# A change to a kernel

A Trainium2 kernel in Tile. Each change is traced through the code before it is run; then its result is given, and at the end why.

## The inputs

From the reference program:

~~~python
D_MODEL = 1024
BATCH = 1
SEQ = 512
DEPTH = 1
F_WIDTH = D_MODEL
F_GROUPS = 4
F_GROUP_DIM = F_WIDTH // F_GROUPS
M_WIDTH = 2 * D_MODEL
M_HEADS = 4
M_HEAD_DIM = M_WIDTH // M_HEADS
QKV_BLOCK = 4
CONV_K = 5
CHUNK = 128
N_BRANCHES = 2
EPS = 1e-6
IN_COLS = 2 * F_WIDTH + 3 * M_WIDTH + N_BRANCHES * D_MODEL
kernel_name = "hybrid_fnet_mlstm_gated_block"
_drawn_inputs = setup_inputs
def setup_inputs(seed: int = 0) -> dict:
    key = jax.random.key(seed)
    ks = jax.random.split(key, 24)
    def nrm(k, shape, scale):
        return jax.random.normal(k, shape, jnp.float32) * scale
    gate_in = 3 * M_WIDTH
    f_bias = jnp.broadcast_to(jnp.linspace(3.0, 6.0, M_HEADS, dtype=jnp.float32), (DEPTH, M_HEADS))
    nb = M_WIDTH // QKV_BLOCK
    return {
        "x": nrm(ks[0], (BATCH, SEQ, D_MODEL), 1.0),
        "norm_w": 1.0 + nrm(ks[1], (DEPTH, D_MODEL), 0.02),
        "w_in": nrm(ks[2], (DEPTH, D_MODEL, IN_COLS), D_MODEL ** -0.5),
        "w_fourier": nrm(ks[3], (DEPTH, F_WIDTH, D_MODEL), F_WIDTH ** -0.5),
        "conv_w": nrm(ks[4], (DEPTH, CONV_K, M_WIDTH), CONV_K ** -0.5),
        "conv_b": nrm(ks[5], (DEPTH, M_WIDTH), 0.02),
        "w_q": nrm(ks[6], (DEPTH, nb, QKV_BLOCK, QKV_BLOCK), QKV_BLOCK ** -0.5),
        "w_k": nrm(ks[7], (DEPTH, nb, QKV_BLOCK, QKV_BLOCK), QKV_BLOCK ** -0.5),
        "w_v": nrm(ks[8], (DEPTH, nb, QKV_BLOCK, QKV_BLOCK), QKV_BLOCK ** -0.5),
        "w_igate_fwd": nrm(ks[9], (DEPTH, gate_in, M_HEADS), 0.1 * gate_in ** -0.5),
        "b_igate_fwd": nrm(ks[10], (DEPTH, M_HEADS), 0.1),
        "w_fgate_fwd": nrm(ks[11], (DEPTH, gate_in, M_HEADS), 0.1 * gate_in ** -0.5),
        "b_fgate_fwd": f_bias + nrm(ks[12], (DEPTH, M_HEADS), 0.01),
        "w_igate_bwd": nrm(ks[13], (DEPTH, gate_in, M_HEADS), 0.1 * gate_in ** -0.5),
        "b_igate_bwd": nrm(ks[14], (DEPTH, M_HEADS), 0.1),
        "w_fgate_bwd": nrm(ks[15], (DEPTH, gate_in, M_HEADS), 0.1 * gate_in ** -0.5),
        "b_fgate_bwd": f_bias + nrm(ks[16], (DEPTH, M_HEADS), 0.01),
        "hnorm_w": 1.0 + nrm(ks[17], (DEPTH, M_WIDTH), 0.02),
        "skip_w": 1.0 + nrm(ks[18], (DEPTH, M_WIDTH), 0.02),
        "w_mlstm": nrm(ks[19], (DEPTH, M_WIDTH, D_MODEL), M_WIDTH ** -0.5),
        "w_out": nrm(ks[20], (DEPTH, D_MODEL, D_MODEL), D_MODEL ** -0.5),
        "final_norm_w": 1.0 + nrm(ks[21], (D_MODEL,), 0.02),
    }
def setup_inputs(seed=0):
    import zlib
    import numpy as np
    out = dict(_drawn_inputs(seed))
    spreads = {}
    factors = {'norm_w': 3.095,
     'conv_b': 3.349,
     'w_igate_fwd': 3.915,
     'b_igate_fwd': 64.0,
     'w_fgate_fwd': 8.0,
     'w_igate_bwd': 3.878,
     'b_igate_bwd': 26.019,
     'w_fgate_bwd': 8.0,
     'hnorm_w': 53.285,
     'skip_w': 25.273,
     'final_norm_w': 7.58}
    for name, (base, spread) in spreads.items():
        noise = np.random.default_rng([zlib.crc32(name.encode()), seed]).standard_normal(out[name].shape)
        drawn = base * np.exp(spread * noise) if base else spread * noise
        out[name] = __import__('jax').numpy.asarray(drawn.astype(out[name].dtype))
    for name, factor in factors.items():
        out[name] = (out[name] * factor).astype(out[name].dtype)
    return out
~~~

## The kernel

This version passes the check below. Parts that the changes do not touch are left out, as marked.

~~~python
from contextlib import ExitStack
import concourse.bass as bass
import concourse.tile as tile
from concourse import mybir
from concourse._compat import with_exitstack
F32 = mybir.dt.float32
F32R = mybir.dt.float32r
AF = mybir.ActivationFunctionType
ALU = mybir.AluOpType
AX = mybir.AxisListType
S = 512
D = 1024
P = 128
NH = 4
EPS = 1e-6
NRAW = 3
NWARM = 10
FROM_PSUM = 8
Z_FIRST = 2
Z_EARLY = 3
Z_FILL = 1
O_POOL = (0, 1, 2, 3)
Z_POOL = (0, 1)
CONV0 = 3
CLAG = 5
GP0 = 3
FOLD_AT = 3
XML0 = 2
GLAG = 4
def XML_ENG(gp, ve, i):
    return gp if i >= XML0 else ve
UNORM = 4
V_NW, V_CB, V_CW, V_HN, V_SK = 0, 8, 24, 104, 120
V_WQ, V_WV, V_WK, V_WKR, V_END = 136, 200, 264, 328, 584
C_ID, C_MASK, C_BSEL, C_SEL, C_END = 0, 128, 160, 168, 296
F_CC, F_ST, F_ROW, F_END = 0, 514, 1026, 1155
@with_exitstack
def hybrid_block(ctx: ExitStack, tc, xT, xn, units, vecs, gates, gbias, consts, dft, fnw, out):
    nc = tc.nc
    te, ve, se, gp = nc.tensor, nc.vector, nc.scalar, nc.gpsimd
    top = ctx.enter_context(tc.tile_pool(name="top", bufs=1))
    ps = ctx.enter_context(tc.tile_pool(name="ps", bufs=4, space=bass.MemoryType.PSUM))
    count = [0]
    def tl(tag, shape, dtype=F32, bufs=1):
        count[0] += 1
        return top.tile(shape, dtype, tag=tag, name=f"{tag}_{count[0]}", bufs=bufs)
    def bank(tag, cols=512, rows=P):
        count[0] += 1
        return ps.tile([rows, cols], F32, tag=tag, name=f"{tag}_{count[0]}", bufs=4)
    def t2k(dtype=F32, cols=S):
        return tl("t2k", [P, cols], dtype, bufs=3)
    def hi_of(dst, src, scale=1.0):
        se.activation(dst, src, AF.Copy, scale=scale)
    def lo_of(eng, dst, src, hi):
        eng.tensor_tensor(out=dst, in0=src, in1=hi.bitcast(F32), op=ALU.subtract)
    def mm3(acc, wh, wl, xh, xl, start, stop):
        te.matmul(acc, wh, xh, start=start, stop=False)
        te.matmul(acc, wh, xl, start=False, stop=False)
        te.matmul(acc, wl, xh, start=False, stop=stop)
    nunits = units.shape[0]
    raws, split = {}, {}
    state = {"raw": 0, "split": 0, "next": 0}
    def fetch():
        i = state["raw"]
        if i < nunits:
            raws[i] = tl("raw", [P, 1024], bufs=NRAW)
            nc.sync.dma_start(raws[i], units[i])
            state["raw"] += 1
    def raw_unit(i):
        while state["raw"] <= i:
            fetch()
        return raws.pop(i)
    def prepare(eng=None):
        i = state["split"]
        if i < nunits - 8:
            r = raw_unit(i)
            hi = tl("whi", [P, 1024], F32R, bufs=2)
            lo = tl("wlo", [P, 1024], F32R, bufs=2)
            hi_of(hi, r)
            lo_of(eng or ve, lo, r, hi)
            split[i] = (hi, lo)
            state["split"] += 1
            fetch()
    def unit(eng=None, ahead=1):
        i = state["next"]
        while state["split"] < min(i + 1 + ahead, nunits - 8):
            prepare(eng)
        state["next"] += 1
        return split.pop(i)
    ones = tl("ones", [P, P])
# ... lines 91 to 96 left out
    for n in range(NWARM):
        te.matmul(junk[:, 0:P], ones, ones, start=True, stop=True)
    vc = tl("vecs", [P, V_WKR])
    def col(o):
        return vc[:, o : o + 1]
    xt2 = [tl(t, [P, 2, S]) for t in ("so0", "so1", "sz0", "sz1")]
    xt = [xt2[k // 2][:, k % 2, :] for k in range(8)]
    nc.sync.dma_start(vc[:, 0:8], vecs[:, 0:8])
    nc.sync.dma_start(xt[0], xT[0])
    raws[0] = tl("raw", [P, 1024], bufs=NRAW)
    state["raw"] = state["split"] = 1
    split[0] = (tl("whi", [P, 1024], F32R, bufs=2), tl("wlo", [P, 1024], F32R, bufs=2))
    for n in range(2):
        hs = slice(n * S, (n + 1) * S)
        nc.sync.dma_start(raws[0][:, hs], units[0][:, hs])
        hi_of(split[0][0][:, hs], raws[0][:, hs])
        lo_of(ve, split[0][1][:, hs], raws[0][:, hs], split[0][0][:, hs])
    for k in range(1, 8):
        nc.sync.dma_start(xt[k], xT[k])
    fetch()
    nc.sync.dma_start(vc[:, 8:V_WKR], vecs[:, 8:V_WKR])
    wkr = tl("a_col", [P, 16, 4, 4])
    nc.sync.dma_start(wkr, vecs[:, V_WKR:V_END].rearrange("p (i c d) -> p i c d", i=16, c=4))
    ident_c = tl("consts", [P, C_END])
    nc.sync.dma_start(ident_c, consts)
    ident = ident_c[:, C_ID : C_ID + P]
    mask = ident_c[:, C_MASK : C_MASK + 32]
    grep = {}
    for n, t in enumerate(("sa5", "sb5", "sa6", "sb6", "sa7", "sb7")):
        j, half = n // 2, n % 2
        grep[j, half] = tl(t, [P, 8, 16, 4])
        nc.sync.dma_start(grep[j, half], gates[:, j, 8 * half : 8 * half + 8].rearrange("p i (g d) -> p i g d", d=4))
    fetch()
    h_hi = [tl(f"hhi{k}", [P, 2, S], F32R) for k in range(4)]
    h_lo = [tl(f"hlo{k}", [P, 2, S], F32R) for k in range(4)]
    def hv(t, k):
        return t[k // 2][:, k % 2, :]
    def wview(name):
        return vc[:, name : name + 64].rearrange("p (i d) -> p i d", i=16)
    xw_hi = [tl(f"sa{8 + k}", [P, S], F32R) for k in range(8)]
    xw_lo = [tl(f"sb{8 + k}", [P, S], F32R) for k in range(8)]
    for k in range(8):
        hi_of(xw_hi[k], xt[k], scale=col(V_NW + k))
        ve.scalar_tensor_tensor(out=xw_lo[k], in0=xt[k], scalar=col(V_NW + k), in1=xw_hi[k].bitcast(F32),
                                op0=ALU.mult, op1=ALU.subtract)
    sqs = []
    for g in range(2):
        part = []
        for k in range(4):
            sq = tl(f"{('sa', 'sb')[g]}{k}", [P, S])
            if g == 0:
                gp.tensor_tensor(out=sq, in0=xt[k], in1=xt[k], op=ALU.mult)
            else:
                se.activation(sq, xt[4 + k], AF.Square)
            part.append(sq)
        for k in range(1, 4):
            (gp, ve)[g].tensor_tensor(out=part[0], in0=part[0], in1=part[k], op=ALU.add)
        sqs.append(part[0])
    w_gate = [tl(f"wf{j}", [P, 16, 32], F32R) for j in range(2)]
    m4 = tl("m4", [P, 16, 4])
    prod = tl("em_r", [P, 16, 4, 4])
    ve.tensor_tensor(out=prod, in0=wkr, in1=wview(V_WQ).unsqueeze(2).to_broadcast([P, 16, 4, 4]), op=ALU.mult)
    ve.tensor_reduce(out=m4, in_=prod, axis=AX.X, op=ALU.add)
    ve.tensor_scalar(out=m4, in0=m4, scalar1=float(512.0 ** -0.5), scalar2=None, op0=ALU.mult)
    def fold_gates():
        folds = [tl("sa4", [P, 2, 16, 16]), tl("sb4", [P, 1, 16, 16])]
        for j, off in enumerate((V_WQ, V_WK, V_WV)):
            dst = folds[j // 2][:, j % 2]
            for half in range(2):
                hs = slice(8 * half, 8 * half + 8)
                g = grep[j, half]
                gp.tensor_tensor(out=g, in0=g, in1=wview(off)[:, hs].unsqueeze(2).to_broadcast([P, 8, 16, 4]), op=ALU.mult)
                ve.tensor_reduce(out=dst[:, hs, :], in_=g, axis=AX.X, op=ALU.add)
        f = folds[0]
        ve.tensor_tensor(out=f[:, 0], in0=f[:, 0], in1=f[:, 1], op=ALU.add)
        for j in range(2):
            src = folds[j][:, 0]
            se.activation(w_gate[j][:, :, 0:16], src, AF.Copy)
            ve.tensor_tensor(out=w_gate[j][:, :, 16:32], in0=src, in1=w_gate[j][:, :, 0:16].bitcast(F32), op=ALU.subtract)
    gate_ps = bank("wk", rows=32)
    pending = []
    xm, xc = {}, {}
    def gate_mm(item, last):
        i, ops = item
        n = 0
        for j, (h, l) in enumerate(ops):
            for r in (h, l):
                te.matmul(gate_ps, w_gate[j][:, i, :], r, start=i == 0 and n == 0, stop=last and n == 3)
                n += 1
    rb = tl("vblk", [P, S])
    def norm_rows():
        ssq = bank("wk", cols=4)
        for b in range(4):
            for g in range(2):
                te.matmul(ssq[:, b : b + 1], sqs[g][:, b * P : (b + 1) * P], ones[:, 0:1], start=g == 0, stop=g == 1)
        rc = tl("rc", [P, 4])
        ve.tensor_scalar(out=rc, in0=ssq, scalar1=1.0 / D, scalar2=EPS, op0=ALU.mult, op1=ALU.add)
        gp.tensor_tensor(out=rc, in0=rc, in1=mhalf[:, 0:1].to_broadcast([P, 4]), op=ALU.pow)
        diag = tl("sa1", [P, 4, P])
        ve.tensor_tensor(out=diag, in0=ident.unsqueeze(1).to_broadcast([P, 4, P]),
                         in1=rc.unsqueeze(2).to_broadcast([P, 4, P]), op=ALU.mult)
        rbp = bank("wk")
        te.matmul(rbp, ones, diag.rearrange("p b c -> p (b c)"), start=True, stop=True)
        se.activation(rb, rbp, AF.Copy)
    def norm_h(ks):
        for k in ks:
            t = xt[k]
            gp.tensor_tensor(out=t, in0=t, in1=rb, op=ALU.mult)
            hi_of(hv(h_hi, k), t, scale=col(V_NW + k))
            ve.scalar_tensor_tensor(out=hv(h_lo, k), in0=t, scalar=col(V_NW + k), in1=hv(h_hi, k).bitcast(F32),
                                    op0=ALU.mult, op1=ALU.subtract)
    slots = ["phi", "plo", "vhi", "vlo"]
    def conv(i, src):
        cv = t2k()
        cw = [col(V_CW + 5 * i + k) for k in range(5)]
        se.activation(cv, src, AF.Identity, scale=cw[2], bias=col(V_CB + i))
        for k, o, s in ((0, slice(2, 512), slice(0, 510)), (1, slice(1, 512), slice(0, 511)),
                        (3, slice(0, 511), slice(1, 512)), (4, slice(0, 510), slice(2, 512))):
            ve.scalar_tensor_tensor(out=cv[:, o], in0=src[:, s], scalar=cw[k], in1=cv[:, o], op0=ALU.mult, op1=ALU.add)
        if i % 6 < 4:
            xmh, xml, xch, xcl = (tl(f"{slots[i % 6]}{n}", [P, S], F32R) for n in range(4))
        else:
            pr = [tl(f"{('so', 'sz')[i % 6 - 4]}{n}", [P, 2, S], F32R) for n in range(2)]
            xmh, xml, xch, xcl = pr[0][:, 0, :], pr[0][:, 1, :], pr[1][:, 0, :], pr[1][:, 1, :]
        hi_of(xmh, src)
        lo_of(XML_ENG(gp, ve, i), xml, xm[i], xmh)
        xc[i] = tl(f"sb{i}", [P, S])
        se.activation(xc[i], cv, AF.Silu)
        hi_of(xch, xc[i])
        lo_of(ve, xcl, xc[i], xch)
        pending.append((i, ((xch, xcl), (xmh, xml))))
    def proj(eng=None):
        wh, wl = unit(eng)
        acc = bank("acc")
        for k in range(8):
            ks = slice(k * P, (k + 1) * P)
            mm3(acc, wh[:, ks], wl[:, ks], hv(h_hi, k), hv(h_lo, k), k == 0, k == 7)
        return acc
    sz = []
    def z_unit(d):
        if not sz:
            z2 = [tl(f"sz{n}", [P, 2, S]) for n in range(2)]
            sz.extend(z2[n // 2][:, n % 2, :] for n in range(4))
        acc = proj(gp if d in Z_POOL else ve)
        se.activation(sz[d], acc, AF.Silu)
    late = []
    for i in range(16):
        wh, wl = unit(eng=gp if i >= GP0 else ve)
        acc = bank("acc")
        for k in range(8):
            ks = slice(k * P, (k + 1) * P)
            xh, xl = (xw_hi[k], xw_lo[k]) if i < UNORM else (hv(h_hi, k), hv(h_lo, k))
            mm3(acc, wh[:, ks], wl[:, ks], xh, xl, k == 0, k == 7)
        if i == 0:
            norm_rows()
        xm[i] = tl(f"sa{i}", [P, S])
        if i < UNORM:
            ve.tensor_tensor(out=xm[i], in0=acc, in1=rb, op=ALU.mult)
        else:
            se.activation(xm[i], acc, AF.Copy)
        if i in (1, 2):
            norm_h(range(4 * i - 4, 4 * i))
        if i == FOLD_AT:
            fold_gates()
        late.append((i, xm[i] if i < FROM_PSUM else acc))
        if i >= CONV0 and late:
            conv(*late.pop(0))
        while len(late) > CLAG:
            conv(*late.pop(0))
        if i >= FROM_PSUM - 1:
            while late:
                conv(*late.pop(0))
        while len(pending) > (GLAG if i < FROM_PSUM else 2):
            gate_mm(pending.pop(0), False)
    for d in range(Z_FIRST):
        z_unit(d)
    while pending:
        item = pending.pop(0)
        gate_mm(item, not pending)
    a_col = tl("a_col", [P, 4, 64])
    em_r = tl("em_r", [P, S], F32R)
    mx_r = tl("mx_r", [P, S], F32R)
    bsel = tl("bsel", [P, 8], F32R)
# ... lines 280 to 294 left out
        se.activation(e, e, AF.Exp, scale=-1.0)
        ve.tensor_scalar(out=u, in0=e, scalar1=1.0, scalar2=None, op0=ALU.add)
        ve.scalar_tensor_tensor(out=w, in0=u, scalar=-1.0, in1=e, op0=ALU.add, op1=ALU.subtract)
        se.activation(u, u, AF.Ln)
        ve.scalar_tensor_tensor(out=w, in0=z, scalar=0.0, in1=w, op0=ALU.min, op1=ALU.add)
        ve.tensor_tensor(out=w, in0=w, in1=u, op=ALU.subtract)
        fc = e
        ve.tensor_tensor_scan(out=fc, data0=ones[0:64, 0:1].to_broadcast([64, S]), data1=w, initial=0.0,
                              op0=ALU.mult, op1=ALU.add)
        a, mx = u, z
        ve.tensor_tensor(out=a, in0=ig, in1=fc, op=ALU.subtract)
        ve.tensor_tensor_scan(out=mx, data0=a, data1=a, initial=0.0, op0=ALU.max, op1=ALU.max)
        ve.tensor_tensor(out=fc, in0=fc, in1=mx, op=ALU.add)
        an, mxn, mn = s5, s0, s4
        for dst, srct in ((an, a), (mxn, mx), (mn, fc)):
            ve.tensor_copy(dst[0:32, :], srct[0:32, :])
            ve.tensor_copy(dst[32:64, ::-1], srct[32:64, :])
        for dst, srct in ((mx_r, mxn), (em_r, mn)):
# ... lines 313 to 316 left out
    def gate_cols(an):
        tp = bank("acc", cols=256)
        for b in range(4):
            te.transpose(tp[:, b * 64 : (b + 1) * 64], an[:, b * P : (b + 1) * P], ident[0:64, 0:64])
        ve.tensor_copy(a_col.rearrange("p b r -> p (b r)"), tp)
    ones_r = tl("ones_r", [P, 1], F32R)
    se.activation(ones_r, ones[:, 0:1], AF.Copy)
    u_hi, u_lo = {}, {}
    rows = gate_chain()
    for h in range(NH):
        c0 = 4 * h
        mb = tl("t2k", [P, 4, 32, 4], bufs=3)
        vb = tl("vblk", [P, 4, 32, 4])
        mh = tl("mhi", [P, 4, P], F32R)
        ml = tl("mlo", [P, 4, P], F32R)
        mk = mask.unsqueeze(1).unsqueeze(3).to_broadcast([P, 4, 32, 4])
        gp.tensor_tensor(out=mb, in0=m4[:, c0 : c0 + 4, :].unsqueeze(2).to_broadcast([P, 4, 32, 4]), in1=mk, op=ALU.mult)
        gp.tensor_tensor(out=vb, in0=wview(V_WV)[:, c0 : c0 + 4, :].unsqueeze(2).to_broadcast([P, 4, 32, 4]), in1=mk, op=ALU.mult)
        mbf = mb.rearrange("p i n c -> p i (n c)")
        vbf = vb.rearrange("p i n c -> p i (n c)")
        hi_of(mh, mbf)
        lo_of(ve, ml, mbf, mh)
        xh, xl, qh, ql = [], [], [], []
        for d in range(4):
            a_, b_ = tl(f"phi{d}", [P, S], F32R), tl(f"plo{d}", [P, S], F32R)
            hi_of(a_, xc[c0 + d])
            lo_of(ve, b_, xc[c0 + d], a_)
            xh.append(a_)
            xl.append(b_)
        for d in range(4):
            acc = bank("wk")
            mm3(acc, mh[:, d, :], ml[:, d, :], xh[d], xl[d], True, True)
            a_, b_ = tl(f"vhi{d}", [P, S], F32R), tl(f"vlo{d}", [P, S], F32R)
            hi_of(a_, acc)
            lo_of(ve, b_, acc, a_)
            qh.append(a_)
            ql.append(b_)
        def decay():
            ws = [tl(f"wf{b}", [P, 640]) for b in range(4)]
            for dr in range(2):
                bc = bank("acc")
                te.matmul(bc, bsel[:, 4 * dr + h : 4 * dr + h + 1].to_broadcast([P, P]), mx_r, start=True, stop=True)
                for b in range(4):
                    n = (b + 1) * P
                    o, s = (slice(n, 640), slice(b * P, S)) if dr == 0 else (slice(0, n), slice(0, n))
                    r = 32 * dr + h
                    se.activation(ws[b][:, o], bc[:, s], AF.Exp, scale=-1.0, bias=a_col[:, b, r : r + 1])
            for b in range(4):
                n = (b + 1) * P
                blk = ws[b][:, n : n + P]
                gp.affine_select(out=blk, in_=blk, compare_op=ALU.is_ge, fill=0.0, base=0,
                                 pattern=[[1, P]], channel_multiplier=-1)
                blk = ws[b][:, n - P : n]
                gp.affine_select(out=blk, in_=blk, compare_op=ALU.is_ge, fill=0.0, base=0,
                                 pattern=[[-1, P]], channel_multiplier=1)
            return ws
# ... lines 373 to 388 left out
        ops = [bank("acc") for _ in range(4)]
        def o_unit(n):
            wh, wl = unit(eng=gp if n in O_POOL else ve)
            for k2 in range(2):
                k = 2 * n + k2
                for t in range(4):
                    ts = slice(t * P, (t + 1) * P)
                    ks = slice(k2 * S, (k2 + 1) * S)
                    te.matmul(ops[t], hv(h_hi, k)[:, ts], wh[:, ks], start=k == 0, stop=False)
                    te.matmul(ops[t], hv(h_hi, k)[:, ts], wl[:, ks], start=False, stop=False)
                    te.matmul(ops[t], hv(h_lo, k)[:, ts], wh[:, ks], start=False, stop=k == 7)
        o_unit(0)
        so2 = [tl(f"so{n}", [P, 2, S]) for n in range(2)]
        so = [so2[t // 2][:, t % 2, :] for t in range(4)]
        def o_gate():
            for t in range(4):
                se.activation(so[t], ops[t], AF.Sigmoid)
        for b in range(4):
            n = (b + 1) * P
            ve.tensor_tensor(out=ws[b][:, 0:n], in0=sps[b][:, 0:n], in1=ws[b][:, 0:n], op=ALU.mult)
            ve.tensor_tensor(out=ws[b][:, n:640], in0=sps[b][:, n - P : S], in1=ws[b][:, n:640], op=ALU.mult)
        sf, sb_ = t2k(), t2k()
        for eng, acc, first, rest, off in ((ve, sf, 0, (1, 2, 3), P), (gp, sb_, 3, (2, 1, 0), 0)):
            for b in rest:
# ... lines 413 to 415 left out
                if b == rest[0]:
# ... lines 417 to 419 left out
                    eng.tensor_copy(acc[:, keep], ws[first][:, keepw])
                    fr = slice(2 * P, 640) if off else slice(0, n)
                    eng.tensor_tensor(out=acc[:, rng], in0=ws[first][:, fr], in1=ws[b][:, wr], op=ALU.add)
                else:
                    eng.tensor_tensor(out=acc[:, rng], in0=acc[:, rng], in1=ws[b][:, wr], op=ALU.add)
        o_unit(1)
        rs = []
        for dr, acc in enumerate((sf, sb_)):
            em = tl(("mhi", "mlo")[dr], [P, S])
            bc = bank("wk")
            te.matmul(bc, bsel[:, 4 * dr + h : 4 * dr + h + 1].to_broadcast([P, P]), em_r, start=True, stop=True)
            se.activation(em, bc, AF.Exp, scale=-1.0)
            sh, sl = tl(f"vhi{3 - dr}", [P, S], F32R), tl(f"vlo{3 - dr}", [P, S], F32R)
            hi_of(sh, acc)
            lo_of(ve, sl, acc, sh)
            den = bank("wk")
            for part, rr in enumerate((sh, sl)):
                te.matmul(den, ones_r[:, 0:1].to_broadcast([P, P]), rr, start=part == 0, stop=part == 1)
            r = t2k()
            se.activation(r, den, AF.Abs)
            ve.tensor_tensor(out=r, in0=r, in1=em, op=ALU.max)
            ve.reciprocal(out=r, in_=r)
            rs.append(r)
        o_unit(2)
        whi, wlo = [], []
        for b in range(4):
            n = (b + 1) * P
            ve.tensor_tensor(out=ws[b][:, n:640], in0=rs[0][:, n - P : S], in1=ws[b][:, n:640], op=ALU.mult)
            ve.tensor_tensor(out=ws[b][:, 0:n], in0=rs[1][:, 0:n], in1=ws[b][:, 0:n], op=ALU.mult)
            ve.tensor_tensor(out=ws[b][:, n - P : n], in0=ws[b][:, n - P : n], in1=ws[b][:, n : n + P], op=ALU.add)
# ... lines 450 to 487 left out
        for d in range(4):
# ... lines 489 to 495 left out
            u_hi[c] = tl(f"sa{c}", [P, S], F32R)
            u_lo[c] = tl(f"sb{c}", [P, S], F32R)
            hi_of(u_hi[c], uu)
            lo_of(ve, u_lo[c], uu, u_hi[c])
    mg = []
    for j in range(8):
        acc = proj()
        t = tl(f"{('vhi', 'vlo')[j // 4]}{j % 4}", [P, S])
        se.activation(t, acc, AF.Sigmoid)
        mg.append(t)
    for j in range(8):
        acc = bank("acc")
        for half in range(2):
            wh, wl = unit()
            for k in range(8):
                c = 8 * half + k
                ks = slice(k * P, (k + 1) * P)
                mm3(acc, wh[:, ks], wl[:, ks], u_hi[c], u_lo[c], c == 0, c == 15)
        ve.tensor_tensor(out=mg[j], in0=acc, in1=mg[j], op=ALU.mult)
# ... lines 515 to 524 left out
    def stage1(g, xf):
        lv = tl(f"so{g % 2}", [P, 2, 2, 256])
        xe, xo = lv[:, 0], lv[:, 1]
        fe = tl(f"phi{g % 2}", [P, 2, 257])
        fo = tl(f"plo{g % 2}", [P, 2, 256])
        fwd, rev = xf[:, :, 1:256], xf[:, :, 511:256:-1]
        ve.tensor_tensor(out=xe[:, :, 1:256], in0=fwd, in1=rev, op=ALU.add)
        ve.tensor_tensor(out=xo[:, :, 1:256], in0=fwd, in1=rev, op=ALU.subtract)
        x0, xmid = xf[:, :, 0:1], xf[:, :, 256:257]
        gp.tensor_tensor(out=fe[:, :, 0:1], in0=x0, in1=xmid, op=ALU.add)
        gp.tensor_tensor(out=fe[:, :, 129:130], in0=x0, in1=xmid, op=ALU.subtract)
        gp.memset(fo[:, :, 0:1], 0.0)
        ve.tensor_tensor(out=fe[:, :, 1:128], in0=xe[:, :, 1:128], in1=xe[:, :, 255:128:-1], op=ALU.add)
        ve.tensor_tensor(out=fe[:, :, 130:257], in0=xe[:, :, 1:128], in1=xe[:, :, 255:128:-1], op=ALU.subtract)
        ve.tensor_tensor(out=fo[:, :, 1:128], in0=xo[:, :, 1:128], in1=xo[:, :, 255:128:-1], op=ALU.subtract)
        ve.tensor_tensor(out=fo[:, :, 128:255], in0=xo[:, :, 1:128], in1=xo[:, :, 255:128:-1], op=ALU.add)
        ve.tensor_copy(fe[:, :, 128:129], xe[:, :, 128:129])
        ve.tensor_copy(fo[:, :, 255:256], xo[:, :, 128:129])
        uv = tl(f"phi{2 + g % 2}", [P, 514])
        ul = tl("ul", [1, 129], bufs=2)
        p1 = bank("wk")
        for n, o in enumerate((0, 129)):
            for c in range(2):
                te.matmul(p1[:, 129 * n : 129 * n + 129], fe[:, c, o : o + P], d_ch[:, c, 0:129], start=c == 0, stop=c == 1)
        se.activation(uv[:, 0:258], p1[:, 0:258], AF.Copy)
        p2 = bank("wk")
        for n in range(2):
            for c in range(2):
                te.matmul(p2[:, P * n : P * n + P], fo[:, c, P * n : P * n + P], d_ch[:, c, 129:257], start=c == 0, stop=c == 1)
        for c in range(2):
            te.matmul(p2[0:1, 256:385], fe[:, c, 128:129], d_ch[:, c, 0:129], start=c == 0, stop=c == 1)
        se.activation(uv[:, 258:514], p2[:, 0:256], AF.Copy)
        ve.tensor_copy(ul, p2[0:1, 256:385])
        for n in range(2):
            gp.tensor_copy(mid[:, n, 32 * g : 32 * g + 1], uv[:, 129 * n + 128 : 129 * n + 129])
        gp.tensor_copy(mid_l[:, 32 * g : 32 * g + 1], ul[:, 128:129])
        return uv, ul
    ys = {}
    ev, od = d_pos[:, 0:129], d_pos[:, 129:257]
    def stage2(g, uv, ul):
        ab = bank("wk")
        te.matmul(ab[:, 0:257:2], uv[:, 0:128], ev, start=True, stop=False)
        te.matmul(ab[:, 0:257:2], ul[:, 0:128], d_row, start=False, stop=True)
        te.matmul(ab[:, 1:256:2], uv[:, 129:257], od, start=True, stop=True)
        te.matmul(ab[:, 258:511:2], uv[:, 258:386], d_pos[:, 257:384], start=True, stop=True)
        te.matmul(ab[:, 257:512:2], uv[:, 386:514], d_pos[:, 384:512], start=True, stop=True)
        bsb = tl(("mhi", "mlo")[g % 2], [P, 255])
        se.activation(bsb, ab[:, 257:512], AF.Copy)
        for n, (o1, o2) in enumerate(((ALU.subtract, ALU.add), (ALU.add, ALU.subtract))):
            y = tl(f"sa{2 * g + n}", [P, S])
            ve.tensor_tensor(out=y[:, 1:256], in0=ab[:, 1:256], in1=bsb, op=o1)
            ve.tensor_tensor(out=y[:, 511:256:-1], in0=ab[:, 1:256], in1=bsb, op=o2)
            ve.tensor_copy(y[:, 0:257:256], ab[:, 0:257:256])
            ys[2 * g + n] = y
# ... lines 579 to 589 left out
    for g in range(4):
        xf = tl(f"sz{g % 2}", [P, 2, S])
        for n in range(2):
            acc = proj()
            se.activation(xf[:, n, :], acc, AF.Copy)
        xfs[g] = xf
        if g > 0:
            uvs[g - 1] = stage1(g - 1, xfs.pop(g - 1))
        if g > 1:
            stage2(g - 2, *uvs.pop(g - 2))
    f_hi, f_lo = {}, {}
    for n, j in enumerate((0, 2, 4, 6, 1, 3, 5, 7)):
        acc = proj()
        s_ = t2k()
        se.activation(s_, acc, AF.Silu)
        if n == 0:
            uvs[3] = stage1(3, xfs.pop(3))
        if n == 1:
            stage2(2, *uvs.pop(2))
        if n == 2:
            stage2(3, *uvs.pop(3))
            middle()
        y = ys.pop(j)
        ve.tensor_tensor(out=y, in0=y, in1=s_, op=ALU.mult)
# ... lines 614 to 617 left out
    m_hi, m_lo = [], []
    fn = tl("sz0", [P, D])
    nc.sync.dma_start(fn, fnw)
    for j in range(8):
        acc = proj()
        ga = t2k()
        se.activation(ga, acc, AF.Sigmoid)
        wh, wl = unit()
        acc = bank("acc")
        for k in range(8):
            ks = slice(k * P, (k + 1) * P)
            mm3(acc, wh[:, ks], wl[:, ks], f_hi[k], f_lo[k], k == 0, k == 7)
        ve.tensor_tensor(out=ga, in0=acc, in1=ga, op=ALU.mult)
        ve.tensor_tensor(out=ga, in0=ga, in1=mg[j], op=ALU.add)
# ... lines 632 to 662 left out
        for half in range(2):
# ... lines 664 to 667 left out
        ts = slice(t * P, (t + 1) * P)
        zs = []
        for half in range(2):
# ... lines 671 to 684 left out
        gp.tensor_tensor(out=r, in0=ss[:, 0:1], in1=ss[:, 1:2], op=ALU.add)
        gp.tensor_scalar(out=r, in0=r, scalar1=1.0 / D, scalar2=EPS, op0=ALU.mult, op1=ALU.add)
        gp.tensor_tensor(out=r, in0=r, in1=mhalf, op=ALU.pow)
        se.activation(zs[0], zs[0], AF.Copy, scale=r)
        ve.tensor_scalar(out=zs[1], in0=zs[1], scalar1=r, scalar2=None, op0=ALU.mult)
        for half in range(2):
            nc.sync.dma_start(out[ts, half * S : (half + 1) * S], zs[half])
def _layouts(inputs):
    import numpy as np
    w_in = np.asarray(inputs["w_in"])[0]
    def cols(c0, n=128, perm=None):
        idx = np.arange(c0, c0 + n) if perm is None else perm
        return w_in[:, idx].reshape(8, 128, n).transpose(1, 0, 2).reshape(128, 8 * n)
    def moving(w, c0):
        return [w[2 * i * 128 : (2 * i + 2) * 128, c0 : c0 + 512].reshape(2, 128, 512).transpose(1, 0, 2).reshape(128, 1024)
                for i in range(4)]
    fperm = []
    for g in range(4):
        fperm.append(256 * g + np.arange(128))
        fperm.append(256 * g + np.concatenate([[128], np.arange(255, 128, -1)]))
    us = [cols(2048 + 128 * i) for i in range(16)]
    for h in range(4):
        z = [cols(4096 + 512 * h + 128 * d) for d in range(4)]
        early = Z_EARLY if h == 0 else 0
        us += z[:early] + moving(w_in, 6144 + 512 * h) + z[early:]
    us += [cols(9216 + 128 * j) for j in range(8)]
    wm = np.asarray(inputs["w_mlstm"])[0]
    for j in range(8):
        for half in range(2):
            us.append(wm[1024 * half : 1024 * half + 1024, 128 * j : 128 * j + 128]
                      .reshape(8, 128, 128).transpose(1, 0, 2).reshape(128, 1024))
# ... lines 716 to 723 left out
    units = np.stack(us)
    x = np.asarray(inputs["x"])[0]
    xT = x.T.reshape(8, 128, 512)
    def per_ch(v):
        return np.asarray(v).reshape(-1, 128).T
    def blk(w):
        return np.asarray(w)[0].reshape(16, 128, 4).transpose(1, 0, 2).reshape(128, 64)
# ... lines 731 to 735 left out
    gates = np.stack([np.repeat(gw[2048 * j : 2048 * j + 2048].reshape(512, 4, 16).transpose(0, 2, 1).reshape(512, 64), 4, axis=0).reshape(16, 128, 64).transpose(1, 0, 2)
                      for j in range(3)], axis=1)
# ... lines 738 to 744 left out
    for dr in range(2):
# ... lines 746 to 766 left out
def kernel(**inputs):
# ... lines 768 to 771 left out
    arrays, args = {}, []
    for name, a in _layouts(inputs):
        a = np.ascontiguousarray(a)
        arrays[f"in_{name}_dram"] = a
        args.append(nc.dram_tensor(f"in_{name}_dram", a.shape, mybir.dt.from_np(a.dtype), kind="ExternalInput").ap())
    args.append(nc.dram_tensor("out_0_dram", (S, D), F32, kind="ExternalOutput").ap())
# ... lines 778 to 782 left out
~~~

## The check

Each version is built for the chip and then run in the instruction-level simulator with its race detector on. The run must end, and the outputs must be finite and agree with the reference within bounds. A version can fail by a data race, a semaphore race, a deadlock, NaN or inf, wrong values, a read of memory that it has not written, or a refusal by the build. The simulator fills memory that was never written with NaN and refuses most reads of bytes that still belong to an earlier tile. Tile gives a tile its slot at its first write; tiles of one tag take their slots in the order in which the code first writes them, while other ready work may be reordered; a deadlock over slots is found when the kernel is built.

## Change 1, to the kernel above

~~~diff
--- before.py
+++ after.py
@@ -15,21 +15,34 @@
 EPS = 1e-6
 NRAW = 3
 NWARM = 10
-FROM_PSUM = 8
-Z_FIRST = 2
-Z_EARLY = 3
+FROM_PSUM = 12
+SQ_ACT = 8
+Z_FIRST = 3
+Z_EARLY = 4
 Z_FILL = 1
-O_POOL = (0, 1, 2, 3)
-Z_POOL = (0, 1)
-CONV0 = 3
-CLAG = 5
-GP0 = 3
-FOLD_AT = 3
-XML0 = 2
-GLAG = 4
+O_POOL = ()
+Z_POOL = ()
+CONV0 = 2
+CLAG = 2
+GP0 = 99
+FOLD_AT = 7
+SSQ_AT = (2, 4)
+RB_AT = (3, 2)
+LOAD_AT = 3
+Z_AT = ()
+ZS = 1
+NU0 = 2
+PARTS = 2
+XML0 = 99
+GLAG = 2
 def XML_ENG(gp, ve, i):
     return gp if i >= XML0 else ve
+def SQ_ADD(gp, ve):
+    return (gp if SQ_POOL else ve, ve)
 UNORM = 4
+SQ_POOL = 0
+FOLD_DVE = 0
+HN_DVE = ()
 V_NW, V_CB, V_CW, V_HN, V_SK = 0, 8, 24, 104, 120
 V_WQ, V_WV, V_WK, V_WKR, V_END = 136, 200, 264, 328, 584
 C_ID, C_MASK, C_BSEL, C_SEL, C_END = 0, 128, 160, 168, 296
@@ -53,8 +66,10 @@
         se.activation(dst, src, AF.Copy, scale=scale)
     def lo_of(eng, dst, src, hi):
         eng.tensor_tensor(out=dst, in0=src, in1=hi.bitcast(F32), op=ALU.subtract)
-    def mm3(acc, wh, wl, xh, xl, start, stop):
-        te.matmul(acc, wh, xh, start=start, stop=False)
+    def pin(ins, on=True):
+        return tc.keep_in_program_order(ins) if on else ins
+    def mm3(acc, wh, wl, xh, xl, start, stop, pinned=False):
+        pin(te.matmul(acc, wh, xh, start=start, stop=False), pinned)
         te.matmul(acc, wh, xl, start=False, stop=False)
         te.matmul(acc, wl, xh, start=False, stop=stop)
     nunits = units.shape[0]
@@ -99,21 +114,38 @@
     vc = tl("vecs", [P, V_WKR])
     def col(o):
         return vc[:, o : o + 1]
-    xt2 = [tl(t, [P, 2, S]) for t in ("so0", "so1", "sz0", "sz1")]
-    xt = [xt2[k // 2][:, k % 2, :] for k in range(8)]
+    xt = [tl(f"{('vhi', 'vlo')[k // 4]}{k % 4}", [P, S]) for k in range(8)]
     nc.sync.dma_start(vc[:, 0:8], vecs[:, 0:8])
-    nc.sync.dma_start(xt[0], xT[0])
-    raws[0] = tl("raw", [P, 1024], bufs=NRAW)
-    state["raw"] = state["split"] = 1
-    split[0] = (tl("whi", [P, 1024], F32R, bufs=2), tl("wlo", [P, 1024], F32R, bufs=2))
-    for n in range(2):
-        hs = slice(n * S, (n + 1) * S)
-        nc.sync.dma_start(raws[0][:, hs], units[0][:, hs])
-        hi_of(split[0][0][:, hs], raws[0][:, hs])
-        lo_of(ve, split[0][1][:, hs], raws[0][:, hs], split[0][0][:, hs])
-    for k in range(1, 8):
+    x_hi = [tl(f"hhi{k}", [P, 2, S], F32R) for k in range(4)]
+    x_lo = [tl(f"hlo{k}", [P, 2, S], F32R) for k in range(4)]
+    def hv(t, k):
+        return t[k // 2][:, k % 2, :]
+    def load_x(k):
         nc.sync.dma_start(xt[k], xT[k])
-    fetch()
+        hi_of(hv(x_hi, k), xt[k], scale=col(V_NW + k))
+        ve.scalar_tensor_tensor(out=hv(x_lo, k), in0=xt[k], scalar=col(V_NW + k), in1=hv(x_hi, k).bitcast(F32),
+                                op0=ALU.mult, op1=ALU.subtract)
+    def load_part(i, n):
+        if n == 0:
+            raws[i] = tl("raw", [P, 1024], bufs=NRAW)
+            if i < 2:
+                split[i] = (tl("whi", [P, 1024], F32R, bufs=2), tl("wlo", [P, 1024], F32R, bufs=2))
+            else:
+                split[i] = (tl("so0", [P, 1024], F32R), tl("so1", [P, 1024], F32R))
+        w = 1024 // PARTS
+        hs = slice(n * w, (n + 1) * w)
+        nc.sync.dma_start(raws[i][:, hs], units[i][:, hs])
+        hi_of(split[i][0][:, hs], raws[i][:, hs])
+        lo_of(ve, split[i][1][:, hs], raws[i][:, hs], split[i][0][:, hs])
+    state["raw"] = state["split"] = NU0
+    for n in range(PARTS):
+        for k in range(n * 8 // PARTS, (n + 1) * 8 // PARTS):
+            load_x(k)
+            if k == n * 8 // PARTS:
+                for i in range(NU0):
+                    load_part(i, n)
+    for i in range(NU0):
+        raws.pop(i)
     nc.sync.dma_start(vc[:, 8:V_WKR], vecs[:, 8:V_WKR])
     wkr = tl("a_col", [P, 16, 4, 4])
     nc.sync.dma_start(wkr, vecs[:, V_WKR:V_END].rearrange("p (i c d) -> p i c d", i=16, c=4))
@@ -121,36 +153,22 @@
     nc.sync.dma_start(ident_c, consts)
     ident = ident_c[:, C_ID : C_ID + P]
     mask = ident_c[:, C_MASK : C_MASK + 32]
-    grep = {}
-    for n, t in enumerate(("sa5", "sb5", "sa6", "sb6", "sa7", "sb7")):
-        j, half = n // 2, n % 2
-        grep[j, half] = tl(t, [P, 8, 16, 4])
-        nc.sync.dma_start(grep[j, half], gates[:, j, 8 * half : 8 * half + 8].rearrange("p i (g d) -> p i g d", d=4))
-    fetch()
-    h_hi = [tl(f"hhi{k}", [P, 2, S], F32R) for k in range(4)]
-    h_lo = [tl(f"hlo{k}", [P, 2, S], F32R) for k in range(4)]
-    def hv(t, k):
-        return t[k // 2][:, k % 2, :]
+    for n in range(2):
+        fetch()
     def wview(name):
         return vc[:, name : name + 64].rearrange("p (i d) -> p i d", i=16)
-    xw_hi = [tl(f"sa{8 + k}", [P, S], F32R) for k in range(8)]
-    xw_lo = [tl(f"sb{8 + k}", [P, S], F32R) for k in range(8)]
-    for k in range(8):
-        hi_of(xw_hi[k], xt[k], scale=col(V_NW + k))
-        ve.scalar_tensor_tensor(out=xw_lo[k], in0=xt[k], scalar=col(V_NW + k), in1=xw_hi[k].bitcast(F32),
-                                op0=ALU.mult, op1=ALU.subtract)
     sqs = []
     for g in range(2):
         part = []
         for k in range(4):
             sq = tl(f"{('sa', 'sb')[g]}{k}", [P, S])
-            if g == 0:
+            if 4 * g + k >= 8 - SQ_ACT:
+                se.activation(sq, xt[4 * g + k], AF.Square)
+            else:
                 gp.tensor_tensor(out=sq, in0=xt[k], in1=xt[k], op=ALU.mult)
-            else:
-                se.activation(sq, xt[4 + k], AF.Square)
             part.append(sq)
         for k in range(1, 4):
-            (gp, ve)[g].tensor_tensor(out=part[0], in0=part[0], in1=part[k], op=ALU.add)
+            (SQ_ADD(gp, ve)[g]).tensor_tensor(out=part[0], in0=part[0], in1=part[k], op=ALU.add)
         sqs.append(part[0])
     w_gate = [tl(f"wf{j}", [P, 16, 32], F32R) for j in range(2)]
     m4 = tl("m4", [P, 16, 4])
@@ -158,14 +176,20 @@
     ve.tensor_tensor(out=prod, in0=wkr, in1=wview(V_WQ).unsqueeze(2).to_broadcast([P, 16, 4, 4]), op=ALU.mult)
     ve.tensor_reduce(out=m4, in_=prod, axis=AX.X, op=ALU.add)
     ve.tensor_scalar(out=m4, in0=m4, scalar1=float(512.0 ** -0.5), scalar2=None, op0=ALU.mult)
+    grep = {}
+    def load_gates():
+        for n, t in enumerate(("sa13", "sb13", "sa14", "sb14", "sa15", "sb15")):
+            j, half = n // 2, n % 2
+            grep[j, half] = tl(t, [P, 8, 16, 4])
+            pin(nc.sync.dma_start(grep[j, half], gates[:, j, 8 * half : 8 * half + 8].rearrange("p i (g d) -> p i g d", d=4)))
     def fold_gates():
-        folds = [tl("sa4", [P, 2, 16, 16]), tl("sb4", [P, 1, 16, 16])]
+        folds = [tl("sa12", [P, 2, 16, 16]), tl("sb12", [P, 1, 16, 16])]
         for j, off in enumerate((V_WQ, V_WK, V_WV)):
             dst = folds[j // 2][:, j % 2]
             for half in range(2):
                 hs = slice(8 * half, 8 * half + 8)
                 g = grep[j, half]
-                gp.tensor_tensor(out=g, in0=g, in1=wview(off)[:, hs].unsqueeze(2).to_broadcast([P, 8, 16, 4]), op=ALU.mult)
+                pin((ve if FOLD_DVE else gp).tensor_tensor(out=g, in0=g, in1=wview(off)[:, hs].unsqueeze(2).to_broadcast([P, 8, 16, 4]), op=ALU.mult))
                 ve.tensor_reduce(out=dst[:, hs, :], in_=g, axis=AX.X, op=ALU.add)
         f = folds[0]
         ve.tensor_tensor(out=f[:, 0], in0=f[:, 0], in1=f[:, 1], op=ALU.add)
@@ -183,92 +207,96 @@
             for r in (h, l):
                 te.matmul(gate_ps, w_gate[j][:, i, :], r, start=i == 0 and n == 0, stop=last and n == 3)
                 n += 1
-    rb = tl("vblk", [P, S])
+    rb = tl("rb", [P, S])
+    rc = tl("rc", [P, 4])
     def norm_rows():
         ssq = bank("wk", cols=4)
         for b in range(4):
             for g in range(2):
                 te.matmul(ssq[:, b : b + 1], sqs[g][:, b * P : (b + 1) * P], ones[:, 0:1], start=g == 0, stop=g == 1)
-        rc = tl("rc", [P, 4])
         ve.tensor_scalar(out=rc, in0=ssq, scalar1=1.0 / D, scalar2=EPS, op0=ALU.mult, op1=ALU.add)
         gp.tensor_tensor(out=rc, in0=rc, in1=mhalf[:, 0:1].to_broadcast([P, 4]), op=ALU.pow)
+        return rc
+    def norm_bcast():
         diag = tl("sa1", [P, 4, P])
         ve.tensor_tensor(out=diag, in0=ident.unsqueeze(1).to_broadcast([P, 4, P]),
                          in1=rc.unsqueeze(2).to_broadcast([P, 4, P]), op=ALU.mult)
         rbp = bank("wk")
         te.matmul(rbp, ones, diag.rearrange("p b c -> p (b c)"), start=True, stop=True)
         se.activation(rb, rbp, AF.Copy)
-    def norm_h(ks):
-        for k in ks:
-            t = xt[k]
-            gp.tensor_tensor(out=t, in0=t, in1=rb, op=ALU.mult)
-            hi_of(hv(h_hi, k), t, scale=col(V_NW + k))
-            ve.scalar_tensor_tensor(out=hv(h_lo, k), in0=t, scalar=col(V_NW + k), in1=hv(h_hi, k).bitcast(F32),
-                                    op0=ALU.mult, op1=ALU.subtract)
-    slots = ["phi", "plo", "vhi", "vlo"]
-    def conv(i, src):
+    slots = ["phi", "plo", "so", "vhi", "vlo"]
+    def conv(i):
+        src = xm[i]
         cv = t2k()
         cw = [col(V_CW + 5 * i + k) for k in range(5)]
         se.activation(cv, src, AF.Identity, scale=cw[2], bias=col(V_CB + i))
         for k, o, s in ((0, slice(2, 512), slice(0, 510)), (1, slice(1, 512), slice(0, 511)),
                         (3, slice(0, 511), slice(1, 512)), (4, slice(0, 510), slice(2, 512))):
             ve.scalar_tensor_tensor(out=cv[:, o], in0=src[:, s], scalar=cw[k], in1=cv[:, o], op0=ALU.mult, op1=ALU.add)
-        if i % 6 < 4:
-            xmh, xml, xch, xcl = (tl(f"{slots[i % 6]}{n}", [P, S], F32R) for n in range(4))
+        if i % 5 == 2:
+            pr = [tl(f"so{n}", [P, 2, S], F32R) for n in range(2)]
+            xmh, xml, xch, xcl = pr[0][:, 0, :], pr[0][:, 1, :], pr[1][:, 0, :], pr[1][:, 1, :]
         else:
-            pr = [tl(f"{('so', 'sz')[i % 6 - 4]}{n}", [P, 2, S], F32R) for n in range(2)]
-            xmh, xml, xch, xcl = pr[0][:, 0, :], pr[0][:, 1, :], pr[1][:, 0, :], pr[1][:, 1, :]
+            xmh, xml, xch, xcl = (tl(f"{slots[i % 5]}{n}", [P, S], F32R) for n in range(4))
         hi_of(xmh, src)
-        lo_of(XML_ENG(gp, ve, i), xml, xm[i], xmh)
+        lo_of(XML_ENG(gp, ve, i), xml, src, xmh)
         xc[i] = tl(f"sb{i}", [P, S])
         se.activation(xc[i], cv, AF.Silu)
         hi_of(xch, xc[i])
         lo_of(ve, xcl, xc[i], xch)
         pending.append((i, ((xch, xcl), (xmh, xml))))
-    def proj(eng=None):
+    def proj(eng=None, hook=None):
         wh, wl = unit(eng)
         acc = bank("acc")
         for k in range(8):
+            if hook and k in hook:
+                hook[k]()
             ks = slice(k * P, (k + 1) * P)
-            mm3(acc, wh[:, ks], wl[:, ks], hv(h_hi, k), hv(h_lo, k), k == 0, k == 7)
+            mm3(acc, wh[:, ks], wl[:, ks], hv(x_hi, k), hv(x_lo, k), k == 0, k == 7, bool(hook and k in hook))
         return acc
+    def evac(dst, acc, func=None):
+        ve.tensor_tensor(out=dst, in0=acc, in1=rb, op=ALU.mult)
+        if func:
+            se.activation(dst, dst, func)
     sz = []
+    def new_sz():
+        z2 = [tl(f"sz{n}", [P, 2, S]) for n in range(2)]
+        sz.extend(z2[n // 2][:, n % 2, :] for n in range(4))
     def z_unit(d):
         if not sz:
-            z2 = [tl(f"sz{n}", [P, 2, S]) for n in range(2)]
-            sz.extend(z2[n // 2][:, n % 2, :] for n in range(4))
-        acc = proj(gp if d in Z_POOL else ve)
-        se.activation(sz[d], acc, AF.Silu)
-    late = []
+            new_sz()
+        evac(sz[d], proj(gp if d in Z_POOL else ve), AF.Silu)
+    late, late_ev = [], []
+    order = [("z", d) for d in range(ZS)]
     for i in range(16):
-        wh, wl = unit(eng=gp if i >= GP0 else ve)
-        acc = bank("acc")
-        for k in range(8):
-            ks = slice(k * P, (k + 1) * P)
-            xh, xl = (xw_hi[k], xw_lo[k]) if i < UNORM else (hv(h_hi, k), hv(h_lo, k))
-            mm3(acc, wh[:, ks], wl[:, ks], xh, xl, k == 0, k == 7)
-        if i == 0:
-            norm_rows()
-        xm[i] = tl(f"sa{i}", [P, S])
-        if i < UNORM:
-            ve.tensor_tensor(out=xm[i], in0=acc, in1=rb, op=ALU.mult)
+        order += [("z", d) for d, at in Z_AT if at == i] + [("x", i)]
+    for n, (kind, i) in enumerate(order):
+        acc = proj(gp if n >= GP0 else ve, {SSQ_AT[1]: norm_rows} if n == SSQ_AT[0] else {RB_AT[1]: norm_bcast} if n == RB_AT[0] else None)
+        if kind == "z":
+            if not sz:
+                new_sz()
+            late_ev.append((None, sz[i], acc, AF.Silu))
         else:
-            se.activation(xm[i], acc, AF.Copy)
-        if i in (1, 2):
-            norm_h(range(4 * i - 4, 4 * i))
-        if i == FOLD_AT:
+            xm[i] = tl(f"sa{i}", [P, S])
+            late_ev.append((i, xm[i], acc, None))
+        if n >= RB_AT[0]:
+            while late_ev:
+                j, *args = late_ev.pop(0)
+                evac(*args)
+                if j is not None:
+                    late.append(j)
+        if n == LOAD_AT:
+            load_gates()
+        if n == FOLD_AT:
             fold_gates()
-        late.append((i, xm[i] if i < FROM_PSUM else acc))
-        if i >= CONV0 and late:
-            conv(*late.pop(0))
-        while len(late) > CLAG:
-            conv(*late.pop(0))
-        if i >= FROM_PSUM - 1:
+        if n >= CONV0 and late:
+            conv(late.pop(0))
+        if kind == "x" and i >= FROM_PSUM - 1:
             while late:
-                conv(*late.pop(0))
+                conv(late.pop(0))
         while len(pending) > (GLAG if i < FROM_PSUM else 2):
             gate_mm(pending.pop(0), False)
-    for d in range(Z_FIRST):
+    for d in range(ZS + len(Z_AT), Z_FIRST):
         z_unit(d)
     while pending:
         item = pending.pop(0)
@@ -319,21 +347,22 @@
         for b in range(4):
             te.transpose(tp[:, b * 64 : (b + 1) * 64], an[:, b * P : (b + 1) * P], ident[0:64, 0:64])
         ve.tensor_copy(a_col.rearrange("p b r -> p (b r)"), tp)
-    ones_r = tl("ones_r", [P, 1], F32R)
-    se.activation(ones_r, ones[:, 0:1], AF.Copy)
+    half = tl("half", [P, 2, 2])
+    gp.memset(half, 0.0)
+    for dr in range(2):
+        gp.memset(half[:, dr, dr : dr + 1], 1.0)
+    half_r = tl("half_r", [P, 2, P], F32R)
+    se.activation(half_r.rearrange("p r (j m) -> p r j m", j=2), half.unsqueeze(3).to_broadcast([P, 2, 2, 64]), AF.Copy)
     u_hi, u_lo = {}, {}
     rows = gate_chain()
     for h in range(NH):
         c0 = 4 * h
         mb = tl("t2k", [P, 4, 32, 4], bufs=3)
-        vb = tl("vblk", [P, 4, 32, 4])
         mh = tl("mhi", [P, 4, P], F32R)
         ml = tl("mlo", [P, 4, P], F32R)
         mk = mask.unsqueeze(1).unsqueeze(3).to_broadcast([P, 4, 32, 4])
         gp.tensor_tensor(out=mb, in0=m4[:, c0 : c0 + 4, :].unsqueeze(2).to_broadcast([P, 4, 32, 4]), in1=mk, op=ALU.mult)
-        gp.tensor_tensor(out=vb, in0=wview(V_WV)[:, c0 : c0 + 4, :].unsqueeze(2).to_broadcast([P, 4, 32, 4]), in1=mk, op=ALU.mult)
         mbf = mb.rearrange("p i n c -> p i (n c)")
-        vbf = vb.rearrange("p i n c -> p i (n c)")
         hi_of(mh, mbf)
         lo_of(ve, ml, mbf, mh)
         xh, xl, qh, ql = [], [], [], []
@@ -351,6 +380,9 @@
             lo_of(ve, b_, acc, a_)
             qh.append(a_)
             ql.append(b_)
+        vb = tl("mhi", [P, 4, 32, 4])
+        gp.tensor_tensor(out=vb, in0=wview(V_WV)[:, c0 : c0 + 4, :].unsqueeze(2).to_broadcast([P, 4, 32, 4]), in1=mk, op=ALU.mult)
+        vbf = vb.rearrange("p i n c -> p i (n c)")
         def decay():
             ws = [tl(f"wf{b}", [P, 640]) for b in range(4)]
             for dr in range(2):
@@ -394,15 +426,15 @@
                 for t in range(4):
                     ts = slice(t * P, (t + 1) * P)
                     ks = slice(k2 * S, (k2 + 1) * S)
-                    te.matmul(ops[t], hv(h_hi, k)[:, ts], wh[:, ks], start=k == 0, stop=False)
-                    te.matmul(ops[t], hv(h_hi, k)[:, ts], wl[:, ks], start=False, stop=False)
-                    te.matmul(ops[t], hv(h_lo, k)[:, ts], wh[:, ks], start=False, stop=k == 7)
+                    te.matmul(ops[t], hv(x_hi, k)[:, ts], wh[:, ks], start=k == 0, stop=False)
+                    te.matmul(ops[t], hv(x_hi, k)[:, ts], wl[:, ks], start=False, stop=False)
+                    te.matmul(ops[t], hv(x_lo, k)[:, ts], wh[:, ks], start=False, stop=k == 7)
         o_unit(0)
         so2 = [tl(f"so{n}", [P, 2, S]) for n in range(2)]
         so = [so2[t // 2][:, t % 2, :] for t in range(4)]
         def o_gate():
             for t in range(4):
-                se.activation(so[t], ops[t], AF.Sigmoid)
+                se.activation(so[t], ops[t], AF.Sigmoid, scale=rc[:, t : t + 1])
         for b in range(4):
             n = (b + 1) * P
             ve.tensor_tensor(out=ws[b][:, 0:n], in0=sps[b][:, 0:n], in1=ws[b][:, 0:n], op=ALU.mult)
@@ -423,23 +455,27 @@
                 else:
                     eng.tensor_tensor(out=acc[:, rng], in0=acc[:, rng], in1=ws[b][:, wr], op=ALU.add)
         o_unit(1)
-        rs = []
+        em, bc, den = tl("phi2", [P, S]), bank("wk"), bank("wk")
+        halves = [slice(0, 64), slice(64, 128)]
+        bw = tl("plo2", [P, 2, 64], F32R)
+        se.activation(bw, bsel.bitcast(F32).rearrange("p (r i) -> p r i", r=2)[:, :, h : h + 1].to_broadcast([P, 2, 64]), AF.Copy)
+        te.matmul(bc, bw.rearrange("p r m -> p (r m)"), em_r, start=True, stop=True)
         for dr, acc in enumerate((sf, sb_)):
-            em = tl(("mhi", "mlo")[dr], [P, S])
-            bc = bank("wk")
-            te.matmul(bc, bsel[:, 4 * dr + h : 4 * dr + h + 1].to_broadcast([P, P]), em_r, start=True, stop=True)
-            se.activation(em, bc, AF.Exp, scale=-1.0)
             sh, sl = tl(f"vhi{3 - dr}", [P, S], F32R), tl(f"vlo{3 - dr}", [P, S], F32R)
             hi_of(sh, acc)
             lo_of(ve, sl, acc, sh)
-            den = bank("wk")
             for part, rr in enumerate((sh, sl)):
-                te.matmul(den, ones_r[:, 0:1].to_broadcast([P, P]), rr, start=part == 0, stop=part == 1)
-            r = t2k()
-            se.activation(r, den, AF.Abs)
-            ve.tensor_tensor(out=r, in0=r, in1=em, op=ALU.max)
-            ve.reciprocal(out=r, in_=r)
-            rs.append(r)
+                te.matmul(den, half_r[:, dr, :], rr,
+                          start=dr == 0 and part == 0, stop=dr == 1 and part == 1)
+        se.activation(em, bc, AF.Exp, scale=-1.0)
+        r = t2k()
+        se.activation(r, den, AF.Abs)
+        ve.tensor_tensor(out=r, in0=r, in1=em, op=ALU.max)
+        ve.reciprocal(out=r, in_=r)
+        rs = [tl(t, [P, S]) for t in ("phi3", "plo3")]
+        for dr in range(2):
+            for hp in halves:
+                se.activation(rs[dr][hp], r[halves[dr]], AF.Copy)
         o_unit(2)
         whi, wlo = [], []
         for b in range(4):
@@ -499,9 +535,8 @@
             lo_of(ve, u_lo[c], uu, u_hi[c])
     mg = []
     for j in range(8):
-        acc = proj()
         t = tl(f"{('vhi', 'vlo')[j // 4]}{j % 4}", [P, S])
-        se.activation(t, acc, AF.Sigmoid)
+        evac(t, proj(), AF.Sigmoid)
         mg.append(t)
     for j in range(8):
         acc = bank("acc")
@@ -541,7 +576,7 @@
         ve.tensor_copy(fe[:, :, 128:129], xe[:, :, 128:129])
         ve.tensor_copy(fo[:, :, 255:256], xo[:, :, 128:129])
         uv = tl(f"phi{2 + g % 2}", [P, 514])
-        ul = tl("ul", [1, 129], bufs=2)
+        ul = tl(("half_r", "em_r")[g % 2], [1, 129])
         p1 = bank("wk")
         for n, o in enumerate((0, 129)):
             for c in range(2):
@@ -590,8 +625,7 @@
     for g in range(4):
         xf = tl(f"sz{g % 2}", [P, 2, S])
         for n in range(2):
-            acc = proj()
-            se.activation(xf[:, n, :], acc, AF.Copy)
+            evac(xf[:, n, :], proj())
         xfs[g] = xf
         if g > 0:
             uvs[g - 1] = stage1(g - 1, xfs.pop(g - 1))
@@ -599,9 +633,8 @@
             stage2(g - 2, *uvs.pop(g - 2))
     f_hi, f_lo = {}, {}
     for n, j in enumerate((0, 2, 4, 6, 1, 3, 5, 7)):
-        acc = proj()
         s_ = t2k()
-        se.activation(s_, acc, AF.Silu)
+        evac(s_, proj(), AF.Silu)
         if n == 0:
             uvs[3] = stage1(3, xfs.pop(3))
         if n == 1:
@@ -619,9 +652,8 @@
     fn = tl("sz0", [P, D])
     nc.sync.dma_start(fn, fnw)
     for j in range(8):
-        acc = proj()
         ga = t2k()
-        se.activation(ga, acc, AF.Sigmoid)
+        evac(ga, proj(), AF.Sigmoid)
         wh, wl = unit()
         acc = bank("acc")
         for k in range(8):
@@ -702,10 +734,16 @@
     for g in range(4):
         fperm.append(256 * g + np.arange(128))
         fperm.append(256 * g + np.concatenate([[128], np.arange(255, 128, -1)]))
-    us = [cols(2048 + 128 * i) for i in range(16)]
+    us = [cols(4096 + 128 * d) for d in range(ZS)]
+    zc = ZS + len(Z_AT)
+    for i in range(16):
+        us += [cols(4096 + 128 * d) for d, at in Z_AT if at == i] + [cols(2048 + 128 * i)]
     for h in range(4):
         z = [cols(4096 + 512 * h + 128 * d) for d in range(4)]
         early = Z_EARLY if h == 0 else 0
+        if h == 0:
+            us += z[zc:early] + moving(w_in, 6144) + z[early:]
+            continue
         us += z[:early] + moving(w_in, 6144 + 512 * h) + z[early:]
     us += [cols(9216 + 128 * j) for j in range(8)]
     wm = np.asarray(inputs["w_mlstm"])[0]
~~~

### Trace

1. Hunks in order.
- Constants: `FROM_PSUM = 12`, `Z_FIRST = 3`, `Z_EARLY = 4`, `CONV0 = 2`, `FOLD_AT = 7`, `LOAD_AT = 3`, `GLAG = 2`, `ZS = 1`, `NU0 = 2`, `PARTS = 2`.
- `mm3` gains `pin`.
- `xt` moves to tags vhi0..3 and vlo0..3. Splits of raw x go straight to hhi/hlo, and units 0 and 1 are loaded in halves.
- Gate weights move to sa13..15 and sb13..15, fetched by `load_gates`. Folds move to sa12 and sb12.
- `rb` takes its own tag, and `rc` outlives `norm_rows`. `norm_bcast` is separate, and `norm_h` is gone.
- `conv` cycles five slots. `proj` takes hooks. `evac` multiplies by `rb`.
- The main loop runs over `order`, with z0 first.
- Head: `half_r` replaces `ones_r`, `vb` moves to mhi, both directions share one `den` bank, and `rs` goes to phi3 and plo3.
- Tail: `proj` outputs are evacuated with `rb`, and `ul` is retagged.
- Host: the unit order changes.

2. Unit order. The host emits z0, x0..x15, then `z[1:4]`, `moving`, `z[4:]`, which is empty. The kernel takes z0 and x0..x15 in the loop, and then `z_unit` for d = 1, 2. That leaves z3 before the moving units. Previously 2 were taken of 3 early, also leaving one. The count is 1+16+3+4 = 24, as 16+8 was. The place that takes z3 is in left-out lines, but the difference of one is kept.

3. Prologue slots. `load_part` writes raw 0 and raw 1, and whi/wlo twice with bufs=2. `state["raw"]` and `state["split"]` are both 2. Two `fetch()` calls write raw 2 and raw 3, and raw 3 waits for raw 0, whose readers `hi_of` and `lo_of` are already written. `unit()` at next=0 asks for split 2 and has it. At next=1 it prepares unit 2 in the whi slot of unit 0, whose matmuls were written in trip 0. No cycle arises.

4. Accumulators held back. `late_ev` keeps acc for n=0, 1, 2, and n=3 is the fourth, with bufs=4. Does `rb` need a fifth acc bank? `norm_rows` runs inside n=2 at k=4 and `norm_bcast` inside n=3 at k=2, both on "wk". `rb` is then written before the first `evac`. Four banks suffice.

5. Tags sa0 and sa1. `xm[1]` is created at n=2, while `diag` takes sa1 at n=3, created later but written first. The slot goes to the first write, so the order is square, diag, xm1. `sqs[0]` in sa0 is read by the ssq matmuls in n=2, and xm0 is written after trip 3's proj. Both close.

6. The loop with pending and the fold, trip by trip. The lines are `if n == FOLD_AT: fold_gates()`, `if n >= CONV0 and late: conv(late.pop(0))` and `while len(pending) > (GLAG if i < FROM_PSUM else 2): gate_mm(pending.pop(0), False)`.
- n=0..2: `n >= RB_AT[0]` is false, so `late` is empty and there is no conv.
- n=3 (x2): the evacuations give late=[0,1,2]. `load_gates()` runs. `conv(0)` makes pending 1 long.
- n=4 (x3): late=[1,2,3], `conv(1)`, pending 2.
- n=5 (x4): `conv(2)`, pending 3. i=4 is below 12, so the bound is GLAG=2, and 3 > 2 calls `gate_mm` for item 0.
- n=6 (x5): `conv(3)`, and `gate_mm` for item 1.
- n=7 (x6): `fold_gates()` runs for the first time, then `gate_mm` for item 2.

7. What does `gate_mm` read at n=5? `te.matmul(gate_ps, w_gate[j][:, i, :], r, start=i == 0 and n == 0, ...)` takes `w_gate[0][:, 0, :]` and `w_gate[1][:, 0, :]` as stationary operands. Could another line have filled them? `w_gate = [tl(f"wf{j}", [P, 16, 32], F32R) for j in range(2)]` only names the tiles. The writes are `se.activation(w_gate[j][:, :, 0:16], src, AF.Copy)` and the subtract into `16:32`, both inside `fold_gates`. The only call is the one at n == 7. The printed earlier prologue writes nothing under wf0 or wf1.

8. Could the scheduler put the fold first? A dependency follows the order in which the code is traced. The matmuls of items 0 and 1 come before the writes, so the later write is a write after read and must stay behind them. No read-after-write edge leads from the fold to these matmuls. In the old code the fold ran at i == 3 before the first conv, and `GLAG` was 4, so the first gate matmul came after it. The new constants break that by two items.

9. Form of the failure. The tile has no written bytes, and no slot either, since a slot comes at first write. The operand is therefore unwritten memory, NaN in the simulator or refused as a read. A NaN would then enter `gate_ps`, but the unwritten read is met before that.

10. Remaining places.
- The five conv slots suffice for a lag of at most 5, and pending stays at 2 or 3.
- Folds in sa12 precede xm12 at n=13, and grep in sa13 precedes xm13 at n=14.
- `den` has one start over its bank (dr 0, part 0) and one stop. `half_r[:, dr, :]` covers all 128 output partitions with zeros in the other half, so the accumulation is sound.
- `rs` copies 64 partitions starting at 0 or 64 from SBUF.
- `rc[:, t : t + 1]` scales token rows in `o_gate`, which matches the `[token, column]` layout of `ops[t]`.
- `tc.keep_in_program_order` is called on matmuls, DMAs and Pool products. The Trainium skill does not say what it does, so nothing rests on it.
- `_layouts`, `gate_chain`, `kernel` and `middle` are partly left out. None of them runs inside trips 3 to 7.

11. Weighing. The gate matmuls of x0 and x1 read `w_gate` two trips before its only writer, on every schedule. Nothing else traced fails earlier. The forecast is a read of never-written memory. A stop at build over the missing slot is the nearest alternative, with a NaN report behind it.

Verdict before the run: it reads memory that it has not written, or goes out of bounds (chance of passing: 4 in 100).

### Result

The version read memory that it had not written, or went out of bounds.

~~~text
RuntimeError: Attempt to read data for sbuf tensor wf0_40_169 (id: 44) accessed memory that's uninitialized
~~~

## Trying a fix

Step 7 found this fault: wf0 in the message is `w_gate[0]`, read at n=5 although `FOLD_AT = 7` delays its writes. The fold must precede that read. Raising `GLAG` to 4 instead would by the code also put the first `gate_mm` behind the fold, at n=7; it would leave seven pending items over five conv slots at n=12, where three convs run together, much as the kernel before the change leaves eight over six at i=7.

~~~diff
--- before.py
+++ after.py
@@ -26,5 +26,5 @@
 CLAG = 2
 GP0 = 99
-FOLD_AT = 7
+FOLD_AT = 5
 SSQ_AT = (2, 4)
 RB_AT = (3, 2)
~~~

At n=5 the fold now stands before `conv` and the first `gate_mm`, so both gate tiles are written first. `load_gates` has run at n=3, and sa12 to sa15 and sb12 to sb15 are still free of xm and xc. With `GLAG` at 2, pending peaks at five at n=12, just as many as the slots. The remaining risk is a fault in the rebuilt head or tail, where left-out lines share tags, that the first fault hid. Chance of passing: 80 in 100.

The patched version passed the check.

The check passed, so the patch cures the fault: the writers of both gate tiles are now traced ahead of their readers. The risk named for the head and tail, which rested on left-out lines, did not show; the patched version was not run on a chip. The fold gives up two trips of distance from `load_gates`. `FOLD_AT = 4` would also precede the read by the code, untried.

## Why change 1 failed

The rule that decides the case comes from the code and the message: an operand's writer must be traced before its reader, since no dependency makes a read wait for a later write. Before the change, `FOLD_AT = 3` put the fold ahead of the first `conv`. By the code, a chip would be harmed: items 0 and 1 would put products of stale SBUF bytes into `gate_ps`. That is not run.

The trace in hindsight. The forecast of the trace was right, and steps 6 to 8 decided it; the patched version bears them out.

Step 10 is false in "pending stays at 2 or 3": at n=12 conv(9), conv(10) and conv(11) all run on top of items 7 and 8, so it reaches 5. The five slots still hold, since conv(11) reuses the slot of item 6, already consumed. Step 11 is inexact in "two trips before its only writer": that holds for x0 at n=5, while x1 at n=6 is one trip early.

The result settles the doubt in steps 9 and 11 between a build stop over the missing slot, a NaN and a refused unwritten read: the read was refused as uninitialized. Steps 2 and 10 rested on left-out lines for the place that takes z3 and for `_layouts`; both said so.

To carry over. When a change retimes a software pipeline through constants, list trip by trip when the first consumer is issued and when the one-time producer of its operand runs; here `GLAG`, `CONV0`, `RB_AT`, which keeps `late` empty until n=3, and `FOLD_AT` had to be checked together.
